# Two transformer blocks: gated hybrid attention, product-key experts, stick-breaking and latent attention

A Trainium2 kernel in Tile, and a series of changes to it. Each change is traced through the code, then its result is given.

The kernel keeps activations transposed in SBUF as a high and a low F32R part, and each projection runs three matmuls per 128-row slice into a PSUM tile that another engine reads out. Weights stream through the shared tags `wr`, `wh` and `wl`, and `gemv_T` computes seven of the modulation vectors, in slots 2 to 8 of `modT`, with vector-engine multiply-adds and a matmul against `ones`. The first block runs gated linear and neighbourhood attention, then routes tokens to experts: three token blocks go through a dense loop over all expert groups, and the fourth gathers its rows by indirect DMA. The second block runs stick-breaking and latent attention, gates and merges them, and adds the result to `xt`. Pools with a fixed number of slots per tag, together with dependencies tracked tile by tile, order the engines.

## The inputs

The reference program's inputs, by name, type and shape:

~~~text
x: float32 [1, 512, 1024]
c: float32 [1, 1024]
ctx: float32 [1, 256, 1024]
c_ctx: float32 [1024]
w_mod: float32 [1, 1024, 6144]
b_mod: float32 [1, 6144]
norm1: float32 [1, 1024]
norm2: float32 [1, 1024]
w_in: float32 [1, 1024, 4096]
w_out: float32 [1, 1024, 1024]
na_rpb: float32 [1, 8, 15, 31]
hg_lb: float32 [2, 2, 512]
hg_norm: float32 [1, 512]
peer_wq: float32 [1, 1024, 2048]
peer_keys: float32 [1, 8, 2, 128, 128]
peer_u: float32 [1, 16384, 1024]
peer_v: float32 [1, 16384, 1024]
norm_f: float32 [1024]
c_2: float32 [1, 1024]
positions_2: int32 [1, 512]
w_ada_2: float32 [1, 1024, 3072]
b_ada_2: float32 [1, 3072]
norm_gain_2: float32 [1, 1024]
w_in_2: float32 [1, 1024, 5280]
q_norm_gain_2: float32 [1, 384]
w_uq_2: float32 [1, 384, 768]
kv_norm_gain_2: float32 [1, 256]
w_ukv_2: float32 [1, 256, 1024]
w_branch_a_2: float32 [1, 512, 1024]
w_branch_b_2: float32 [1, 512, 1024]
w_out_2: float32 [1, 1024, 1024]
final_norm_gain_2: float32 [1024]
~~~

## The kernel

This version passes the check below. Parts that the changes do not touch are left out, as marked.

~~~python
import math
from contextlib import ExitStack
import numpy as np
import concourse.bass as bass
import concourse.tile as tile
from concourse import mybir
from concourse.masks import make_identity
F32 = mybir.dt.float32
I32 = mybir.dt.int32
U32 = mybir.dt.uint32
AF = mybir.ActivationFunctionType
OP = mybir.AluOpType
AX = mybir.AxisListType
PSUM = bass.MemoryType.PSUM
P = 128
T = 512
L = 256
TC = T + L
D = 1024
KT = D // P
NB = T // P
EPS = 1e-6
NEG = -1e30
GW = 256
NA_W = ((0, 2), (0, 3), (1, 3), (2, 2))
def _cols(w, width=GW):
    k, n = w.shape
    return w.reshape(k // P, P, n // width, width).transpose(2, 1, 0, 3).reshape(n // width, P, (k // P) * width)
def _pcol(v):
    v = v.reshape(-1, v.shape[-1])
    return v.reshape(v.shape[0], -1, P).transpose(2, 0, 1).reshape(P, -1)
# ... lines 32 to 52 left out
def layout(i):
# ... lines 54 to 93 left out
    rope[64:, 0] = np.tile(inv, 4)
    rope[64:, 1] = np.tile(np.concatenate([-np.ones(16), np.ones(16)]), 2)
# ... lines 96 to 101 left out
    cm = np.zeros((P, T), np.float32)
    cm[:, 384:] = np.where(t > s, np.float32(NEG), np.float32(0))
    f["cmask"] = cm
    f["smask"] = np.concatenate([t >= s, t < s], axis=1).astype(np.float32)
    return {k: np.ascontiguousarray(v) for k, v in f.items()}
F32R = mybir.dt.float32r
DRAM = bass.MemoryType.DRAM
BF16 = mybir.dt.bfloat16
NDENSE = 3
NS = 8
NSP = 56
GR = 1
LAST = 4
def program(tc, a, out, tap=None):
    nc = tc.nc
    V, S, G, PE, DMA = nc.vector, nc.scalar, nc.gpsimd, nc.tensor, nc.sync
    top = ExitStack()
    def pool(es, name, bufs=1, space=None, side=None):
        kw = dict(name=name, bufs=bufs)
        if space is not None:
            kw["space"] = space
        if side is not None:
            kw["side"] = side
        if space is not DRAM:
            kw["reuse_waits"] = "tile"
        return es.enter_context(tc.tile_pool(**kw))
    def raw(t, off, dims):
        return bass.AP(tensor=t.tensor, offset=t.offset + off, ap=[t.ap[0]] + [list(d) for d in dims])
    def dbg(name, t):
        if tap is not None and name in tap:
            DMA.dma_start(tap[name], t)
# ... lines 133 to 135 left out
    ident = cp.tile([P, P], F32, name="ident")
    make_identity(nc, ident)
    ones = cp.tile([P, P], F32, name="ones")
    V.memset(ones, 1.0)
    mhalf = cp.tile([P, 1], F32, name="mhalf")
    V.memset(mhalf, -0.5)
    vecs = cp.tile([P, 117], F32, name="vecs")
    n1T, ng2T, bmT, baT, qgT, kgT, lbT, n2T = (
        vecs[:, x:y] for x, y in ((0, 8), (8, 16), (16, 64), (64, 88), (88, 91), (91, 93), (93, 109), (109, 117)))
    cs = cp.tile([P, KT, 3], F32, name="cs")
    DMA.dma_start(cs.rearrange("p a b -> p (a b)"), a["cs"])
    DMA.dma_start(vecs, a["vecs"])
    def mm(ps, lhs, rhs, first=True, last=True):
        PE.matmul(ps, lhs, rhs, start=first, stop=last)
    class Split:
        def __init__(self, hi, lo):
            self.hi, self.lo = hi, lo
    class Chunks:
        def __init__(self, n):
            self.t = [None] * n
        def __getitem__(self, ix):
            return self.t[ix[1]][:, ix[2]]
    def split(src, hi, lo, ehi=None, elo=None):
        (ehi or S.copy)(hi, src)
        (elo or G.tensor_tensor)(lo, src, hi.bitcast(F32), op=OP.subtract)
    def wload(name, j, k=KT):
        his, los = [], []
        for k0 in range(0, k, 4):
            n = min(4, k - k0)
            r = wpool["w"].tile([P, 4, GW], F32, name="wr")[:, :n, :]
            DMA.dma_start(r.rearrange("p k n -> p (k n)"), a[name][j][:, k0 * GW:(k0 + n) * GW])
            hi = wpool["w"].tile([P, 4, GW], F32R, name="wh")[:, :n, :]
            lo = wpool["w"].tile([P, 4, GW], F32R, name="wl")[:, :n, :]
            split(r, hi, lo)
            his += [hi[:, i, :] for i in range(n)]
            los += [lo[:, i, :] for i in range(n)]
        return Split(his, los)
    def wload_raw(name, j, k=KT):
        res = []
        for k0 in range(0, k, 4):
            n = min(4, k - k0)
            r = wpool["w"].tile([P, 4, GW], F32, name="wr")[:, :n, :]
            DMA.dma_start(r.rearrange("p k n -> p (k n)"), a[name][j][:, k0 * GW:(k0 + n) * GW])
            res += [r[:, i, :] for i in range(n)]
        return res
    def proj_T(ps, w, m0, m, x, n0, n, k=KT):
        ms, ns = slice(m0, m0 + m), slice(n0, n0 + n)
        for kt in range(k):
            mm(ps[:m, :n], w.hi[kt][:, ms], x.hi[:, kt, ns], kt == 0, False)
            mm(ps[:m, :n], w.hi[kt][:, ms], x.lo[:, kt, ns], False, False)
            mm(ps[:m, :n], w.lo[kt][:, ms], x.hi[:, kt, ns], False, kt == k - 1)
    def proj_N(ps, x, t0, w, n=GW, k=KT):
        ts = slice(t0, t0 + P)
        for kt in range(k):
            mm(ps[:, :n], x.hi[:, kt, ts], w.hi[kt][:, :n], kt == 0, False)
            mm(ps[:, :n], x.hi[:, kt, ts], w.lo[kt][:, :n], False, False)
            mm(ps[:, :n], x.lo[:, kt, ts], w.hi[kt][:, :n], False, kt == k - 1)
    def rsqrt_mean(dst, ss, n):
        w = ss.shape[-1]
        V.tensor_scalar(dst, ss, 1.0 / n, EPS, op0=OP.mult, op1=OP.add)
        G.tensor_tensor(dst, dst, mhalf.to_broadcast([P, w]), op=OP.pow)
    def rstd_of(src, scr):
        ss = sm.tile([P, 1], F32, name="ss")
        S.activation(scr, src, AF.Square, accum_out=ss)
        r = sm.tile([P, 1], F32, name="rstd")
        rsqrt_mean(r, ss, D)
        return r
    csil = cp.tile([P, KT, 2], F32, name="csil")
    S.activation(csil, cs[:, :, 0:2], AF.Sigmoid)
    V.tensor_mul(csil, csil, cs[:, :, 0:2])
    modT = cp.tile([P, 9, KT], F32, name="modT")
    def gemv_T(pl, ps_pool, wname, part, vec, slot, bias, tag="pm"):
        acc = pl.tile([P, D], F32, name="acc", bufs=1)
        for hf in range(4):
            sl = acc[:, hf * GW:(hf + 1) * GW]
            for k0 in (0, 4):
                w = pl.tile([P, 4, GW], F32, name="wg", bufs=2)
                DMA.dma_start(w.rearrange("p k n -> p (k n)"), a[wname][4 * part + hf][:, k0 * GW:(k0 + 4) * GW])
                for i in range(4):
                    kt = k0 + i
                    if kt == 0:
                        V.tensor_scalar_mul(sl, w[:, i, :], vec(kt))
                    else:
                        V.scalar_tensor_tensor(sl, w[:, i, :], vec(kt), sl, op0=OP.mult, op1=OP.add)
        ps = ps_pool.tile([P, 512], F32, name=tag)[:, :2 * KT].rearrange("p (k o) -> p k o", o=2)
        for kt in range(KT):
            mm(ps[:, kt, :], acc[:, kt * P:(kt + 1) * P], ones[:, 0:2])
        V.tensor_add(modT[:, slot, :], ps[:, :, 0], bias)
    def bcast(ps_pool, dst, colT):
        for hf in range(2):
            ps = ps_pool.tile([P, 512], F32, name="pm")
            for k in range(4):
                mm(ps[:, k * P:(k + 1) * P], colT[:, 4 * hf + k:4 * hf + k + 1].to_broadcast([P, P]), ident)
            S.copy(dst[:, hf * 512:(hf + 1) * 512], ps)
    def to_hT(srcs, x, off, A_, B_, tp, stg):
        n = len(srcs) * P
        for kt in range(KT):
            ps = tp.tile([P, 512], F32, name="tp")
            for j, s_ in enumerate(srcs):
                PE.transpose(ps[:, j * P:(j + 1) * P], s_[:, kt * P:(kt + 1) * P], ident)
            t = stg.tile([P, 512], F32, name="hf", bufs=2)
            S.activation(t[:, :n], ps[:, :n], AF.Identity, bias=B_[:, kt:kt + 1], scale=A_[:, kt:kt + 1])
            split(t[:, :n], x.hi[:, kt, off:off + n], x.lo[:, kt, off:off + n], V.tensor_copy, V.tensor_tensor)
    eY = ExitStack()
    yp = pool(eY, "yT", side="right")
    yT = yp.tile([P, KT, T], F32, name="yT")
# ... lines 242 to 246 left out
    hT = Split(hp.tile([P, KT, TC], F32R, name="hTh"), hp.tile([P, KT, TC], F32R, name="hTl"))
    with ExitStack() as es:
# ... lines 249 to 251 left out
        for b in range(NB):
            t = st.tile([P, D], F32, name="xin", bufs=4)
            DMA.dma_start(t, a["x"][b * P:(b + 1) * P, :])
            xs.append(t)
        mrow = st.tile([2, 2 * D], F32, name="mrow", bufs=1)
        for q in range(4):
            ps = pg.tile([P, 512], F32, name=f"pg{q % 2}")
# ... lines 259 to 263 left out
        for b in range(2):
            t = st.tile([P, D], F32, name="xin", bufs=4) if False else st.tile([P, D], F32, name="cin", bufs=2)
            DMA.dma_start(t, a["ctx"][b * P:(b + 1) * P, :])
            xs.append(t)
        pt = pg.tile([P, 2 * KT, 2], F32, name="pt")
        for j in range(2 * KT):
            PE.transpose(pt[:, j, :], mrow[0:2, j * P:(j + 1) * P], ident[0:2, 0:2])
        mx = [cp.tile([P, 2 * KT], F32, name=f"mx{v}") for v in range(2)]
# ... lines 272 to 274 left out
        for t in xs:
            scr = st.tile([P, D], F32, name="scr", bufs=2)
# ... lines 277 to 280 left out
    cosT = cp.tile([P, T], F32, name="cosT")
    with ExitStack() as eh:
        st = pool(eh, "ropes", 1)
        po32 = st.tile([P, T], I32, name="po32")
        DMA.dma_start(po32[64:P], a["pos"].to_broadcast([64, T]))
        rp = st.tile([P, 2], F32, name="rp")
        DMA.dma_start(rp, a["rope"])
        ang = st.tile([P, T], F32, name="ang")
# ... lines 289 to 292 left out
        PIB = 3.1415925
        for lo_, hi_, sh in ((96, P, 0.0), (64, 96, 0.25)):
            nf = st.tile([P, T], F32, name="nf")[lo_:hi_]
            ni = st.tile([P, T], I32, name="ni")[lo_:hi_]
# ... lines 297 to 312 left out
    kT = kvp.tile([P, 4, TC], F32, name="kT")
    vp = kvp.tile([P, 6, 512], F32, name="vp")
    lb0 = cp.tile([P, 8], F32, name="lb0")
    lb1 = cp.tile([P, 8], F32, name="lb1")
    z0, z1 = lbT[:, 0:8], lbT[:, 8:16]
    lm = sm.tile([P, 8], F32, name="lbm")
# ... lines 319 to 327 left out
    with ExitStack() as es:
        gp = pool(es, "gla")
        g2 = pool(es, "gla2", 2)
        lev = gp.tile([P, 7, P], I32, name="lev")
# ... lines 332 to 334 left out
        for p in range(2):
            Fs = [g2.tile([P, 2, TC], F32, name="F") for _ in range(2)]
            for d in range(2):
                w = wload("w_in", 8 + 2 * d + p)
                for h in range(2):
                    F_ = Fs[h]
                    for n0, n in ((0, T), (T, L)):
                        ps = pm.tile([P, 512], F32, name="pm")
# ... lines 343 to 348 left out
            for h in range(2):
                ps = pm.tile([P, 512], F32, name="pm")
                proj_T(ps, w, h * P, P, hT, 0, T)
                Qr = g2.tile([P, T], F32, name="Qr")
# ... lines 353 to 355 left out
            vn = gp.tile([P, 6, GW], F32, name="vn")
            w = wload("w_in", 12 + p)
            for t in range(6):
                ps = pm.tile([P, 512], F32, name="pm")
                proj_N(ps, hT, t * P, w)
                S.copy(vn[:, t, :], ps[:, :GW])
            hgnB = gp.tile([P, GW], F32, name="hgnB")
            DMA.dma_start(hgnB, a["hgn"][:, p * GW:(p + 1) * GW].to_broadcast([P, GW]))
            gs = gp.tile([P, NB, GW], F32, name="gs")
            w = wload("w_in", 14 + p)
            for t in range(NB):
                ps = pm.tile([P, 512], F32, name="pm")
# ... lines 368 to 371 left out
            for h in range(2):
                F_, Qr = Fs[h], Qrs[h]
                vh = vn[:, :, h * P:(h + 1) * P]
                K_ = g2.tile([P, 2, TC], F32, name="K")
                Q_ = g2.tile([P, 2, T], F32, name="Q")
# ... lines 377 to 379 left out
                A_ = g2.tile([P, NB, P], F32, name="A")
                K0 = g2.tile([P, T], F32, name="Kx")
                V.tensor_add(K0, K_[:, 0, :T], K_[:, 1, :T])
                ps = pA.tile([P, NB, P], F32, name="pA")
# ... lines 384 to 388 left out
                for k in range(7):
                    h_ = 1 << k
                    b2 = 2 * h_
                    Kx = g2.tile([P, T], F32, name="Kx")
# ... lines 393 to 396 left out
                    ps = pA.tile([P, NB, P], F32, name="pA")
# ... lines 398 to 406 left out
                    tn = gp.tile([P, 2, nt // 2], F32, name=f"tot{k}")
# ... lines 408 to 412 left out
                St = gp.tile([P, 2, NB, P], F32, name="St")
                for d in range(2):
                    chunks = [4, 5] + ([0, 1, 2] if d == 0 else [3, 2, 1])
                    kn = g2.tile([P, 5, P], F32, name="kn")
                    ps = pA.tile([P, NB, P], F32, name="pA")
                    ps2 = pA.tile([P, NB, P], F32, name="pA")
# ... lines 419 to 422 left out
                    ps = pA.tile([P, NB, P], F32, name="pA")
# ... lines 424 to 432 left out
                ss = sm.tile([P, NB], F32, name="hss")
                rs = sm.tile([P, NB], F32, name="hrs")
                scr = gp.tile([P, P], F32, name="hscr")
                po = pO.tile([P, NB, P], F32, name="pO")
# ... lines 437 to 444 left out
                yn = gp.tile([P, NB, P], F32, name="yn")
                for c in range(NB):
                    V.scalar_tensor_tensor(yn[:, c, :], po[:, c, :], rs[:, c:c + 1], gs[:, c, h * P:(h + 1) * P], op0=OP.mult, op1=OP.mult)
                ps = tp.tile([P, 512], F32, name="tp")
# ... lines 449 to 451 left out
    for j in range(2):
        w = wload("w_in", 4 + j)
        cs_ = slice(j * GW, (j + 1) * GW)
        for t in range(6):
            ps = pm.tile([P, 512], F32, name="pm")
# ... lines 457 to 460 left out
            vt = kvp.tile([P, GW], F32, name="vt", bufs=2)
# ... lines 462 to 466 left out
    for j in range(2):
        w = wload("w_in", 2 + j)
        for m in range(2):
            ps = pm.tile([P, 512], F32, name="pm")
            proj_T(ps, w, m * P, P, hT, 0, T)
            S.copy(kT[:, 2 * j + m, :T].rearrange("p (b r c) -> p b r c", r=8, c=16), ps.rearrange("p (r b c) -> p b r c", b=4, c=16))
            ps = pm.tile([P, 512], F32, name="pm")
            proj_T(ps, w, m * P, P, hT, T, L)
            S.copy(kT[:, 2 * j + m, T:], ps[:, :L])
    with ExitStack() as es:
        np_ = pool(es, "na")
        n2 = pool(es, "na2", 2)
        gv = pool(es, "gemv")
        qT = np_.tile([P, 4, T], F32, name="qT")
        for j in range(2):
            w = wload("w_in", j)
            for m in range(2):
                ps = pm.tile([P, 512], F32, name="pm")
                proj_T(ps, w, m * P, P, hT, 0, T)
                S.mul(qT[:, 2 * j + m, :].rearrange("p (b r c) -> p b r c", r=8, c=16), ps.rearrange("p (r b c) -> p b r c", b=4, c=16), 0.125)
        for part in (2, 3, 4, 5):
            gemv_T(gv, pm, "w_mod", part, lambda kt: csil[:, kt, 0:1], part, bmT[:, part * 8:part * 8 + 8])
        V.scalar_tensor_tensor(modT[:, 4, :], modT[:, 4, :], 1.0, n2T, op0=OP.add, op1=OP.mult)
        pS = pool(es, "pS", 1, PSUM)
        pV = pool(es, "pV", 1, PSUM)
        off = [0, 512, 1152, 1792, 2304]
        for hp2 in range(4):
            pv = pV.tile([P, 4, P], F32, name="pv")
            for hh in range(2):
                h = 2 * hp2 + hh
                bt = n2.tile([P, 2304], F32, name="nab")
                DMA.dma_start(bt, a["nab"][h])
                qh = qT[hh * 64:(hh + 1) * 64, hp2, :]
                kh = kT[hh * 64:(hh + 1) * 64, hp2, :]
                for qb in range(4):
                    k0, nk = NA_W[qb]
                    nw = nk * P
                    n = nw + L
                    ps = pS.tile([P, 1024], F32, name="pS")
                    q_ = qh[:, qb * P:(qb + 1) * P]
                    mm(ps[:, 512 - nw:512], q_, kh[:, k0 * P:k0 * P + nw])
                    mm(ps[:, 512:512 + L], q_, kh[:, T:])
                    sc = n2.tile([P, 640], F32, name="sc", bufs=3)
                    mx_ = sm.tile([P, 1], F32, name="mx")
                    V.tensor_tensor_reduce(out=sc[:, :n], in0=ps[:, 512 - nw:512 + L], in1=bt[:, off[qb]:off[qb + 1]], scale=1.0, scalar=NEG, op0=OP.add, op1=OP.max, accum_out=mx_)
                    V.tensor_scalar_mul(mx_, mx_, -1.0)
                    sum_ = sm.tile([P, 1], F32, name="sum")
                    S.activation(sc[:, :n], sc[:, :n], AF.Exp, bias=mx_, accum_out=sum_)
                    V.reciprocal(sum_, sum_)
                    V.tensor_scalar_mul(sc[:, :n], sc[:, :n], sum_)
                    pT = n2.tile([P, 5, P], F32, name="pT")
                    for g0 in range(0, nk + 2, 3):
                        m = min(3, nk + 2 - g0)
                        pt = tp.tile([P, 512], F32, name="tp")
                        for j in range(m):
                            PE.transpose(pt[:, j * P:(j + 1) * P], sc[:, (g0 + j) * P:(g0 + j + 1) * P], ident)
                        eng = S.copy if g0 == 0 else V.tensor_copy
                        eng(pT[:, g0:g0 + m, :].rearrange("p a b -> p (a b)"), pt[:, :m * P])
                    for j in range(nk + 2):
                        kt = k0 + j if j < nk else 4 + j - nk
                        mm(pv[hh * 64:(hh + 1) * 64, qb, :], vp[:, kt, h * 64:(h + 1) * 64], pT[:, j, :], j == 0, j == nk + 1)
            S.copy(yT[:, hp2, :].rearrange("p (r b c) -> p b r c", b=4, c=16), pv.rearrange("p b (r c) -> p b r c", c=16))
    dbg("yT", yT)
    eH.close()
    ND = NDENSE
    nd = ND * P
    dpx = pool(top, "dramx", 1, DRAM)
    x1d = dpx.tile([NB, P, D], F32, name="x1d")
# ... lines 535 to 537 left out
    h2T = Split(hq.tile([P, KT, T], F32R, name="h2h"), hq.tile([P, KT, T], F32R, name="h2l"))
    eM = ExitStack()
    dp = pool(eM, "dram", 1, DRAM)
    gd = dp.tile([32, P, ND * 4, P], F32, name="gd")
    sd = dp.tile([NSP, P, ND * P], F32, name="sd")
    mp = pool(eM, "mid")
    gt2T = modT[:, 5, :]
    h2g = {b: mp.tile([P, D], F32, name=f"h2_{b}") for b in range(ND, NB)}
    idx = {b: mp.tile([P, P], I32, name=f"idx{b}") for b in range(ND, NB)}
    gate = {b: mp.tile([P, P], F32, name=f"gate{b}") for b in range(ND, NB)}
    selT = [mp.tile([P, 3, P], F32, name=f"selT{b}") for b in range(ND)]
    ior = mp.tile([P, P], F32, name="ior")
    def h2_of(b, x):
        t = h2g[b] if b in h2g else st.tile([P, D], F32, name="h2t")
        r = rstd_of(x, t)
        V.scalar_tensor_tensor(t, x, r, A2, op0=OP.mult, op1=OP.mult)
        V.tensor_add(t, t, B2)
        c0 = b * P
        for g in range(2):
            ps = tp.tile([P, 4, P], F32, name="tp")
            for k in range(4):
                kt = 4 * g + k
                PE.transpose(ps[:, k, :], t[:, kt * P:(kt + 1) * P], ident)
            hi, lo = (x_[:, 4 * g:4 * g + 4, c0:c0 + P] for x_ in (h2T.hi, h2T.lo))
            S.copy(hi, ps)
            V.tensor_tensor(lo, ps, hi.bitcast(F32), op=OP.subtract)
    with ExitStack() as es:
        st = pool(es, "stage2", 2)
        tp = pool(es, "tp2a", 2, PSUM)
        pm = pool(es, "pm2a", 3, PSUM)
        A2 = st.tile([P, D], F32, name="A2", bufs=1)
        B2 = st.tile([P, D], F32, name="B2", bufs=1)
        bcast(pm, A2, modT[:, 4, :])
        bcast(pm, B2, modT[:, 3, :])
        yS = Split(st.tile([P, KT, T], F32R, name="yh", bufs=1), st.tile([P, KT, T], F32R, name="yl", bufs=1))
        gt1 = st.tile([P, D], F32, name="gt1", bufs=1)
        bcast(pm, gt1, modT[:, 2, :])
        xt = [st.tile([P, D], F32, name=f"x{b}", bufs=1) for b in range(NB)]
        for b in range(NB):
            DMA.dma_start(xt[b], a["x"][b * P:(b + 1) * P, :])
        for kt in range(KT):
            split(yT[:, kt, :], yS.hi[:, kt, :], yS.lo[:, kt, :], S.copy, V.tensor_tensor)
        for j in range(4):
            w = wload("w_out", j)
            sl = slice(j * GW, (j + 1) * GW)
            for b in range(NB):
                ps = pm.tile([P, 512], F32, name="pm")
                proj_N(ps, yS, b * P, w)
                t = st.tile([P, GW], F32, name="t1")
                V.tensor_mul(t, ps[:, :GW], gt1[:, sl])
                V.tensor_add(xt[b][:, sl], xt[b][:, sl], t)
        for b in range(NB):
            DMA.dma_start(x1d[b], xt[b])
            dbg(f"x1_{b}", xt[b])
            h2_of(b, xt[b])
    eY.close()
    sbuf = pool(eM, "sbufS", NS)
    pS = pool(eM, "pS3", 2, PSUM)
    eR = ExitStack()
    tp = pool(eR, "tp2", 1, PSUM)
    pm = pool(eR, "pm2", 2, PSUM)
    rb = pool(eR, "routeb")
    r2 = rb
    keysT = rb.tile([P, 16, P], F32, name="keysT")
    DMA.dma_start(keysT.rearrange("p a b -> p (a b)"), a["keysT"])
    ior32 = rb.tile([P, P], I32, name="ior32")
    G.iota(ior32, pattern=[[1, P]], base=0, channel_multiplier=0)
    V.tensor_copy(ior, ior32)
    iob = rb.tile([P, 16, 16], BF16, name="iob")
    V.tensor_copy(iob, ior[:, :16, None].to_broadcast([P, 16, 16]))
    zer = rb.tile([P, P], F32, name="zer")
    V.memset(zer, 0.0)
    def top16(src, w, val, pos):
        t = r2.tile([P, P], F32, name="mr", bufs=2)[:, :w]
        V.max(val[:, 0:8], src)
        V.max_index(pos[:, 0:8], val[:, 0:8], src)
        V.match_replace(t, val[:, 0:8], src, -3e38)
        V.max(val[:, 8:16], t)
        V.max_index(pos[:, 8:16], val[:, 8:16], t)
    REG = ((0, 1, 16, 0), (1, 3, 8, 16), (4, 4, 4, 40), (8, 8, 1, 56))
    def routing(b, sc):
        sv = r2.tile([P, 16, 16], F32, name="sv", bufs=2)
        si = r2.tile([P, 16, 16], U32, name="si", bufs=2)
        for j in range(16):
            top16(sc[:, j, :], P, sv[:, j, :], si[:, j, :])
        sif = r2.tile([P, 8, 2, 16], BF16, name="sif")
        V.tensor_copy(sif.rearrange("p a b c -> p (a b) c"), si)
        cand = r2.tile([P, 8, 64], F32, name="cand")
# ... lines 626 to 630 left out
        tv = r2.tile([P, 8, 16], F32, name="tv")
        ti = r2.tile([P, 8, 16], U32, name="ti")
# ... lines 633 to 636 left out
        for lim in (16, 40, 56):
            m_ = rb.tile([P, P], U32, name=f"msk{lim}")
            V.tensor_scalar(m_, tp_, lim, None, op0=OP.is_ge)
            ms.append(m_)
        ab = r2.tile([P, 2, P], F32, name="ab")
        V.memset(ab[:, 0], 0.0)
        V.tensor_copy(ab[:, 1], tp_)
        for i, (sh, sub, msk) in enumerate(((3, 1.0, 7), (2, 6.0, 3))):
            u = rb.tile([P, P], U32, name="du")
            f_ = rb.tile([P, P], F32, name="df")
# ... lines 647 to 649 left out
            u = rb.tile([P, P], U32, name="du")
            f_ = rb.tile([P, P], F32, name="df")
# ... lines 652 to 654 left out
        f_ = rb.tile([P, P], F32, name="df")
# ... lines 656 to 658 left out
        abb = r2.tile([P, 2, 8, 16], BF16, name="abb")
        V.tensor_copy(abb.rearrange("p s h k -> p s (h k)"), ab)
        sel = []
        for s_ in range(2):
            eq = r2.tile([P, 8, 16, 16], BF16, name="eq", bufs=2)
# ... lines 664 to 667 left out
            t = r2.tile([P, 8, 16], F32, name=f"sel{s_}")
            V.tensor_tensor(t, eq[:, :, 0, :], eq[:, :, 1, :], op=OP.add)
            sel.append(t.rearrange("p a b -> p (a b)"))
        tm = r2.tile([P, 8, 16], F32, name="tm")
        V.tensor_tensor(tm, tv, tv[:, :, 0:1].to_broadcast([P, 8, 16]), op=OP.subtract)
        S.activation(tm, tm, AF.Exp)
        ts_ = r2.tile([P, 8], F32, name="ts")
        V.reduce_sum(ts_, tm, axis=AX.X)
        V.reciprocal(ts_, ts_)
        gt_ = gate[b] if b in gate else r2.tile([P, P], F32, name="gt_")
        V.tensor_tensor(gt_.rearrange("p (h k) -> p h k", k=16), tm, ts_[:, :, None].to_broadcast([P, 8, 16]), op=OP.mult)
        if b in idx:
            V.scalar_tensor_tensor(sel[0], sel[0], 128.0, sel[1], op0=OP.mult, op1=OP.add)
            V.tensor_copy(idx[b], sel[0])
        else:
            ps = tp.tile([P, 4, P], F32, name="tp")
            for j, t in enumerate((sel[0], sel[1], gt_)):
                PE.transpose(ps[:, j, :], t, ident)
            S.copy(selT[b], ps[:, :3, :])
    scs = [rb.tile([P, 16, P], F32, name=f"rsc{i}") for i in range(NB)]
    for j in range(8):
        qT = r2.tile([P, 2, T], F32, name="pqT", bufs=2)
        w = wload("wq", j)
        for m in range(2):
            ps = pm.tile([P, 512], F32, name="pm")
            proj_T(ps, w, m * P, P, h2T, 0, T)
            S.copy(qT[:, m, :], ps)
        for i in range(NB):
            ps = pm.tile([P, 512], F32, name="pm")
# ... lines 697 to 699 left out
    for b in reversed(range(NB)):
        routing(b, scs[b])
    eR.close()
    def s_part(e, elo=None):
        u_ = wpool["w"].tile([P, KT, P], F32, name="wr")
        DMA.dma_start(u_.rearrange("p a b -> p (a b)"), a["uT"][e])
        hi = wpool["w"].tile([P, KT, P], F32R, name="wh")
        lo = wpool["w"].tile([P, KT, P], F32R, name="wl")
        split(u_, hi, lo, S.copy, elo)
        ps = pS.tile([P, 512], F32, name="pS3")
        for kt in range(KT):
# ... lines 711 to 713 left out
        r = sbuf.tile([P, nd], F32, name="S")
# ... lines 715 to 717 left out
    nfB = ug.tile([P, D], F32, name="nfB")
    DMA.dma_start(nfB, a["rows"][0:1, :].to_broadcast([P, D]))
    gt2 = ug.tile([P, D], F32, name="gt2")
    eU = ExitStack()
    up = pool(eU, "uv", 4)
    acc = {b: ug.tile([P, D], F32, name=f"pacc{b}") for b in range(ND, NB)}
    dts = {b: ug.tile([P, P], F32, name=f"dts{b}") for b in range(ND, NB)}
    scr = ug.tile([P, D], F32, name="pscr")
    for b in acc:
        V.memset(acc[b], 0.0)
    GRP = 2
    def gather(b, j0):
        tl = []
        for j in range(j0, j0 + GRP):
            uv = up.tile([P, 2 * D], F32, name="uv")
            G.indirect_dma_start(out=uv, out_offset=None, in_=a["uv"], in_offset=bass.IndirectOffsetOnAxis(ap=idx[b][:, j:j + 1], axis=0))
            V.scalar_tensor_tensor(scr, uv[:, :D], 1.0, h2g[b], op0=OP.mult, op1=OP.mult, accum_out=dts[b][:, j:j + 1])
            tl.append(uv)
        ds_ = dts[b][:, j0:j0 + GRP]
        S.activation(ds_, ds_, AF.Gelu)
        V.tensor_mul(ds_, ds_, gate[b][:, j0:j0 + GRP])
        for j in range(j0, j0 + GRP):
            V.scalar_tensor_tensor(acc[b], tl[j - j0][:, D:], dts[b][:, j:j + 1], acc[b], op0=OP.mult, op1=OP.add)
    todo = [(b, j0) for b in range(ND, NB) for j0 in range(0, P, GRP)]
    prog = [0]
    def run_gather(upto):
        for k in range(prog[0], min(upto, len(todo))):
            gather(*todo[k])
        prog[0] = max(prog[0], upto)
    with ExitStack() as es:
# ... lines 748 to 750 left out
        for b in range(ND):
            i1_, i2_, g_ = (selT[b][:, k, :] for k in range(3))
            for tg in range(4):
                stg = gg.tile([P, P, 32], F32, name="stg")
                for t8 in range(0, 32, 8):
# ... lines 756 to 758 left out
                    Rh = oh.tile([P, 8, P], F32, name="Rh")
                    ri = V.tensor_tensor(Rh, iob8, bc(i1_), op=OP.is_equal)
                    Lq = oh.tile([P, 8, P], F32, name="Lq")
# ... lines 762 to 768 left out
                    for t4 in range(0, 8, 4):
                        ps = pG.tile([P, 4, P], F32, name="pG")
# ... lines 771 to 791 left out
    with ExitStack() as es:
        d2 = pool(eU, "dense2", 2)
        tail = []
        def v_part(bl, z):
            n, Wh, Wl, vh, vl = z
            for b in bl:
                bs = slice(b * P, (b + 1) * P)
                for hf in range(2):
                    hs = slice(hf * 512, (hf + 1) * 512)
                    mm(po[b, hf], Wh[:, bs], vh[:, hs], n == 0, False)
                    mm(po[b, hf], Wh[:, bs], vl[:, hs], False, False)
                    mm(po[b, hf], Wl[:, bs], vh[:, hs], False, n == P - 1)
        ada = pool(eU, "ada")
        pO = pool(es, "pO3", 1, PSUM)
        po = {(b, hf): pO.tile([P, 512], F32, name=f"po{b}_{hf}") for b in range(ND) for hf in range(2)}
        Gt = None
        for n, e in enumerate(order):
# ... lines 809 to 811 left out
            if e < NSP:
                Ss[e] = d2.tile([P, nd], F32, name="Sr")
                DMA.dma_start(Ss[e], sd[e])
            if e % 4 == 0:
                Gt = d2.tile([P, ND * 4, 4, 32], F32, name="Gt")
                DMA.dma_start(Gt.rearrange("p a b c -> p (a b c)"), gd[e // 4].rearrange("p a b -> p (a b)"))
            v_ = wpool["w"].tile([P, D], F32, name="wr")
            DMA.dma_start(v_, a["uv"][e * P:(e + 1) * P, D:])
            vh = wpool["w"].tile([P, D], F32R, name="wh")
            vl = wpool["w"].tile([P, D], F32R, name="wl")
            split(v_, vh, vl)
            W = d2.tile([P, nd], F32, name="W")
            Sv = Ss.pop(e)
            wi = V.tensor_mul(W.rearrange("p (a c) -> p a c", c=32), Sv.rearrange("p (a c) -> p a c", c=32), Gt[:, :, e % 4, :])
            Wh = d2.tile([P, nd], F32R, name="Wh", bufs=LAST)
            Wl = d2.tile([P, nd], F32R, name="Wl", bufs=LAST)
# ... lines 828 to 833 left out
            if n == 40:
                for hf in range(2):
                    ps = pS.tile([P, 512], F32, name="pS3")
                    for k in range(4):
                        mm(ps[:, k * P:(k + 1) * P], gt2T[:, 4 * hf + k:4 * hf + k + 1].to_broadcast([P, P]), ident)
                    S.copy(gt2[:, hf * 512:(hf + 1) * 512], ps)
            if n in (50, 70, 90):
                part = (n - 50) // 20
                gemv_T(ada, pS, "w_ada", part, lambda kt: cs[:, kt, 2:3], 6 + part, baT[:, part * 8:part * 8 + 8], "pS3")
        V.scalar_tensor_tensor(modT[:, 7, :], modT[:, 7, :], 1.0, ng2T, op0=OP.add, op1=OP.mult)
        for b in range(ND):
            for z in tail:
                v_part((b,), z)
        eU.close()
        xp = pool(top, "x", side="right")
        uf = pool(es, "uvf")
        xt = [xp.tile([P, D], F32, name=f"x{b}") for b in range(NB)]
        for b in list(range(ND, NB)) + list(range(ND)):
            DMA.dma_start(xt[b], x1d[b])
            t = uf.tile([P, D], F32, name="fin", bufs=2)
            if b < ND:
# ... lines 855 to 863 left out
            t = uf.tile([P, D], F32, name="xs3", bufs=2)
            r = rstd_of(xt[b], t)
            V.tensor_scalar_mul(t, xt[b], r)
            for g in range(2):
                ps = pS.tile([P, 512], F32, name="pS3").rearrange("p (k c) -> p k c", k=4)
                hf = uf.tile([P, 4, P], F32, name="hf", bufs=2)
# ... lines 870 to 876 left out
    with ExitStack() as es:
        bp = pool(es, "b2")
        hT = h2T
        smask = bp.tile([P, 2, P], F32, name="smask")
        DMA.dma_start(smask.rearrange("p a b -> p (a b)"), a["smask"])
        cmask = bp.tile([P, T], F32, name="cmask")
        DMA.dma_start(cmask, a["cmask"])
        oa = Split(bp.tile([P, 4, T], F32R, name="oah"), Chunks(4))
        obp = pool(es, "ob", side="right")
        ob = Split(obp.tile([P, 4, T], F32R, name="obh"), Chunks(4))
        eL = ExitStack()
        lp = pool(eL, "lat", side="right")
        cq = Split(lp.tile([P, 3, T], F32R, name="cqh"), Chunks(3))
        ck = Split(lp.tile([P, 2, T], F32R, name="ckh"), Chunks(2))
        kpe = lp.tile([P, T], F32, name="kpe")
# ... lines 892 to 895 left out
        def silu_proj(pool_, wname, j0):
            res = []
            for j in range(2):
                w = wload(wname, j0 + j)
                for m in range(2):
                    ps = pm.tile([P, 512], F32, name="pm")
                    proj_T(ps, w, m * P, P, hT, 0, T)
                    z = pool_.tile([P, T], F32, name="z", bufs=5)
                    S.activation(z, ps, AF.Sigmoid)
                    V.tensor_mul(z, z, ps)
                    res.append(z)
            return res
        def gate_out(pv, z, pool_, o, c):
            V.tensor_mul(z, pv.rearrange("p a b -> p (a b)"), z)
            o.lo.t[c] = pool_.tile([P, T], F32R, name="z", bufs=5)
            split(z, o.hi[:, c, :], o.lo.t[c], S.copy, V.tensor_tensor)
        def finish(pool_, pr, qb, nkt, pv, hh, vt, h):
            pT = pool_.tile([P, 4, P], F32, name="pT")
            pt = tp.tile([P, 512], F32, name="tp")
            for j in range(nkt):
                PE.transpose(pt[:, j * P:(j + 1) * P], pr[:, j * P:(j + 1) * P], ident)
            eng = S.copy if qb % 2 else V.tensor_copy
            eng(pT.rearrange("p a b -> p (a b)")[:, :nkt * P], pt[:, :nkt * P])
            for j in range(nkt):
                mm(pv[hh * 64:(hh + 1) * 64, qb, :], vt[:, j, h * 64:(h + 1) * 64], pT[:, j, :], j == 0, j == nkt - 1)
        def rope_into(dst, ps):
            t = lp.tile([P, T], F32, name="ropet")
            V.tensor_mul(dst[64:96], ps[64:96], cosT[64:96])
            V.tensor_mul(t[64:96], ps[96:P], cosT[96:P])
            V.tensor_add(dst[64:96], dst[64:96], t[64:96])
        with ExitStack() as eB:
            sp = pool(eB, "sb")
            qT = sp.tile([P, 4, T], F32, name="bqT")
            kT = sp.tile([P, 4, T], F32, name="bkT")
            vn = sp.tile([P, 4, 512], F32, name="bvn")
            zero = sp.tile([P, 1], F32, name="zero")
            V.memset(zero, 0.0)
            for j in range(2):
                w = wload("w_sb", 4 + j)
                for t in list(range(ND, NB)) + list(range(ND)):
                    ps = pm.tile([P, 512], F32, name="pm")
                    proj_N(ps, hT, t * P, w)
                    S.copy(vn[:, t, j * GW:(j + 1) * GW], ps[:, :GW])
            for j in (0, 2, 1, 3):
                w = wload("w_sb", j)
                for m in range(2):
                    ps = pm.tile([P, 512], F32, name="pm")
# ... lines 943 to 949 left out
            for hp2 in range(4):
                pv = pV.tile([P, 4, P], F32, name="pv")
                for hh in range(2):
                    h = 2 * hp2 + hh
                    for qb in range(NB):
                        n = (qb + 1) * P
                        ps = pS.tile([P, 512], F32, name="pS")
                        mm(ps[:, :n], qT[hh * 64:(hh + 1) * 64, hp2, qb * P:(qb + 1) * P], kT[hh * 64:(hh + 1) * 64, hp2, :n])
                        be = bb.tile([P, T], F32, name="be")
                        om = bb.tile([P, T], F32, name="om")
                        ex = bb.tile([P, T + 8], F32, name="ex")
                        S.activation(be[:, :n], ps[:, :n], AF.Sigmoid)
                        S.activation(om[:, :n], ps[:, :n], AF.Sigmoid, scale=-1.0)
                        V.tensor_tensor(om[:, n - P:n], om[:, n - P:n], smask[:, 0, :], op=OP.max)
                        V.tensor_tensor(be[:, n - P:n], be[:, n - P:n], smask[:, 1, :], op=OP.mult)
                        V.memset(ex[:, n:n + 1], 1.0)
                        V.tensor_tensor_scan(raw(ex, n - 1, ((-1, n),)), raw(om, n - 1, ((-1, n),)), zero[:, 0:1].to_broadcast([P, n]), 1.0, op0=OP.mult, op1=OP.add)
                        V.tensor_mul(be[:, :n], be[:, :n], ex[:, 1:n + 1])
                        finish(bb, be, qb, qb + 1, pv, hh, vn, h)
                gate_out(pv, za[hp2], bp, oa, hp2)
        cr = []
        for j in range(3):
            w = wload("w_lat", j)
            for m in range(2):
                ps = pm.tile([P, 512], F32, name="pm")
                proj_T(ps, w, m * P, P, hT, 0, T)
                if 2 * j + m < 5:
                    t = lp.tile([P, T], F32, name="cr", bufs=6)
                    S.copy(t, ps)
                    cr.append(t)
                else:
                    rope_into(kpe, ps)
        for c0, n, gain, dst in ((0, 3, qgT, cq), (3, 2, kgT, ck)):
            ps = pm.tile([P, 512], F32, name="pm")
            for c in range(n):
                sq = lp.tile([P, T], F32, name="ropet")
                S.activation(sq, cr[c0 + c], AF.Square)
                for b in range(NB):
                    mm(ps[:, 8 * c + 2 * b:8 * c + 2 * b + 2], sq[:, b * P:(b + 1) * P], ones[:, 0:2])
            ssq = lp.tile([P, 8], F32, name="ssq")
            V.tensor_copy(ssq, ps[:, 0:8])
            for c in range(1, n):
                V.tensor_tensor(ssq, ssq, ps[:, 8 * c:8 * c + 8], op=OP.add)
            rc = lp.tile([P, 8], F32, name="rc")
            rsqrt_mean(rc, ssq, n * P)
            rb_ = pm.tile([P, 512], F32, name="pm")
            for b in range(NB):
                mm(rb_[:, b * P:(b + 1) * P], rc[:, 2 * b:2 * b + 1].to_broadcast([P, P]), ident)
            for c in range(n):
                t = cr[c0 + c]
                V.scalar_tensor_tensor(t, t, gain[:, c:c + 1], rb_, op0=OP.mult, op1=OP.mult)
                dst.lo.t[c] = lp.tile([P, T], F32R, name="cr", bufs=6)
                split(t, dst.hi[:, c, :], dst.lo.t[c])
# ... lines 1003 to 1005 left out
        qm = ml.tile([P, 8, T], F32, name="qm")
        km = ml.tile([P, 8, T], F32, name="km")
        vm = ml.tile([P, 4, 512], F32, name="vm")
        for j in range(2):
            w = wload("w_uk", j, 2)
            for m in range(2):
                h = 4 * j + 2 * m
                ps = pm.tile([P, 512], F32, name="pm")
# ... lines 1014 to 1017 left out
        for j in range(4):
            w = wload("w_uq", j, 3)
            for m in range(2):
                h = 2 * j + m
                ps = pm.tile([P, 512], F32, name="pm")
# ... lines 1023 to 1025 left out
        for j in range(2):
            w = wload("w_uv", j, 2)
            for t in range(NB):
                ps = pm.tile([P, 512], F32, name="pm")
# ... lines 1030 to 1033 left out
        ga = gap_.tile([P, KT, T], F32, name="ga")
        with ExitStack() as em:
            mb = pool(em, "mlab", 2)
            SC = 1.0 / math.sqrt(96)
            for hp2 in range(4):
                pv = pV.tile([P, 4, P], F32, name="pv")
                for hh in range(2):
                    h = 2 * hp2 + hh
                    for qb in range(NB):
                        n = (qb + 1) * P
                        ps = pS.tile([P, 512], F32, name="pS")
                        mm(ps[:, :n], qm[0:96, h, qb * P:(qb + 1) * P], km[0:96, h, :n])
                        pr = mb.tile([P, T], F32, name="pr")
                        mx_ = sm.tile([P, 1], F32, name="mx")
                        V.tensor_tensor_reduce(out=pr[:, :n], in0=ps[:, :n], in1=cmask[:, T - n:], scale=1.0, scalar=NEG, op0=OP.add, op1=OP.max, accum_out=mx_)
                        V.tensor_scalar_mul(mx_, mx_, -SC)
                        sum_ = sm.tile([P, 1], F32, name="sum")
# ... lines 1051 to 1056 left out
        for j in range(4):
            w = wload("w_gate", 2 + j)
            for m in range(2):
                ps = pm.tile([P, 512], F32, name="pm")
                proj_T(ps, w, m * P, P, hT, 0, T)
                S.copy(ga[:, 2 * j + m, :], ps)
        with ExitStack() as ef:
            fp = pool(ef, "fin", 2)
            gateB = fp.tile([P, D], F32, name="gateB", bufs=1)
            bcast(pm, gateB, modT[:, 8, :])
            mg = Split(fp.tile([P, KT, T], F32R, name="mgh", bufs=1), fp.tile([P, KT, T], F32R, name="mgl", bufs=1))
            for j in range(4):
                wg = wload("w_gate", 6 + j)
                gb = []
                for m in range(2):
                    c = 2 * j + m
                    ps = pm.tile([P, 512], F32, name="pm")
                    proj_T(ps, wg, m * P, P, hT, 0, T)
                    g = fp.tile([P, T], F32, name="gb")
# ... lines 1076 to 1078 left out
                for wn, o, gs in (("w_a", oa, [ga[:, 2 * j, :], ga[:, 2 * j + 1, :]]), ("w_b", ob, gb)):
                    wy = wload(wn, j, 4)
                    for m in range(2):
                        ps = pm.tile([P, 512], F32, name="pm")
# ... lines 1083 to 1088 left out
            fnB = fp.tile([P, D], F32, name="fnB", bufs=1)
            DMA.dma_start(fnB, a["rows"][1:2, :].to_broadcast([P, D]))
            def o2(b, j, w):
                ps = pm.tile([P, 512], F32, name="pm")
                proj_N(ps, mg, b * P, w)
                t = fp.tile([P, GW], F32, name="t1")
                sl = slice(j * GW, (j + 1) * GW)
                V.tensor_mul(t, ps[:, :GW], gateB[:, sl])
                V.tensor_add(xt[b][:, sl], xt[b][:, sl], t)
# ... lines 1098 to 1102 left out
            for b in range(NB):
                o2(b, 3, w)
                scr = fp.tile([P, D], F32, name="fscr", bufs=1)
# ... lines 1106 to 1110 left out
def kernel(**inputs):
# ... lines 1112 to 1116 left out
    for name, arr in host.items():
        arrays[f"in_{name}_dram"] = arr
        args[name] = nc.dram_tensor(f"in_{name}_dram", arr.shape, mybir.dt.from_np(arr.dtype), kind="ExternalInput").ap()
    out = nc.dram_tensor("out_0_dram", (T, D), F32, kind="ExternalOutput").ap()
# ... lines 1121 to 1125 left out
~~~

## The check

Each version is built for the chip and then run in the instruction-level simulator with its race detector on. The run must end, and the outputs must be finite and agree with the reference within bounds. A version can fail by a data race (a PSUM bank conflict among them), a semaphore race, a deadlock, NaN or inf, wrong values, a read of memory that it has not written, or a refusal by the build. The simulator fills memory that was never written with NaN and refuses most reads of bytes that still belong to an earlier tile. Tile gives a tile its slot at its first write; tiles of one tag take their slots in the order in which the code first writes them, while other ready work may be reordered; a deadlock over slots is found when the kernel is built.

## Change 1, to the kernel above

~~~diff
--- before.py
+++ after.py
@@ -680,7 +680,7 @@
             V.scalar_tensor_tensor(sel[0], sel[0], 128.0, sel[1], op0=OP.mult, op1=OP.add)
             V.tensor_copy(idx[b], sel[0])
         else:
-            ps = tp.tile([P, 4, P], F32, name="tp")
+            ps = tp.tile([P, 512], F32, name="tp").rearrange("p (k c) -> p k c", k=4)
             for j, t in enumerate((sel[0], sel[1], gt_)):
                 PE.transpose(ps[:, j, :], t, ident)
             S.copy(selT[b], ps[:, :3, :])
@@ -697,6 +697,12 @@
             for m in range(2):
                 mm(ps[:, m * P:(m + 1) * P], qT[:, m, i * P:(i + 1) * P], keysT[:, 2 * j + m, :])
             S.copy(scs[i][:, 2 * j:2 * j + 2, :].rearrange("p a b -> p (a b)"), ps[:, :GW])
+        if j == 1:
+            gemv_T(rb, tp, "w_mod", 5, lambda kt: csil[:, kt, 0:1], 5, bmT[:, 40:48], "tp")
+        elif j % 2:
+            part = j // 2 - 1
+            gemv_T(rb, tp, "w_ada", part, lambda kt: cs[:, kt, 2:3], 6 + part, baT[:, part * 8:part * 8 + 8], "tp")
+    V.scalar_tensor_tensor(modT[:, 7, :], modT[:, 7, :], 1.0, ng2T, op0=OP.add, op1=OP.mult)
     for b in reversed(range(NB)):
         routing(b, scs[b])
     eR.close()
@@ -801,7 +807,6 @@
                     mm(po[b, hf], Wh[:, bs], vh[:, hs], n == 0, False)
                     mm(po[b, hf], Wh[:, bs], vl[:, hs], False, False)
                     mm(po[b, hf], Wl[:, bs], vh[:, hs], False, n == P - 1)
-        ada = pool(eU, "ada")
         pO = pool(es, "pO3", 1, PSUM)
         po = {(b, hf): pO.tile([P, 512], F32, name=f"po{b}_{hf}") for b in range(ND) for hf in range(2)}
         Gt = None
@@ -837,10 +842,6 @@
                     for k in range(4):
                         mm(ps[:, k * P:(k + 1) * P], gt2T[:, 4 * hf + k:4 * hf + k + 1].to_broadcast([P, P]), ident)
                     S.copy(gt2[:, hf * 512:(hf + 1) * 512], ps)
-            if n in (50, 70, 90):
-                part = (n - 50) // 20
-                gemv_T(ada, pS, "w_ada", part, lambda kt: cs[:, kt, 2:3], 6 + part, baT[:, part * 8:part * 8 + 8], "pS3")
-        V.scalar_tensor_tensor(modT[:, 7, :], modT[:, 7, :], 1.0, ng2T, op0=OP.add, op1=OP.mult)
         for b in range(ND):
             for z in tail:
                 v_part((b,), z)
@@ -992,14 +993,14 @@
                 V.tensor_tensor(ssq, ssq, ps[:, 8 * c:8 * c + 8], op=OP.add)
             rc = lp.tile([P, 8], F32, name="rc")
             rsqrt_mean(rc, ssq, n * P)
-            rb_ = pm.tile([P, 512], F32, name="pm")
+            rb_ = pS.tile([P, 512], F32, name="pS")
             for b in range(NB):
                 mm(rb_[:, b * P:(b + 1) * P], rc[:, 2 * b:2 * b + 1].to_broadcast([P, P]), ident)
             for c in range(n):
                 t = cr[c0 + c]
                 V.scalar_tensor_tensor(t, t, gain[:, c:c + 1], rb_, op0=OP.mult, op1=OP.mult)
                 dst.lo.t[c] = lp.tile([P, T], F32R, name="cr", bufs=6)
-                split(t, dst.hi[:, c, :], dst.lo.t[c])
+                split(t, dst.hi[:, c, :], dst.lo.t[c], S.copy, V.tensor_tensor)
         zb = silu_proj(obp, "w_gate", 0)
         eM2 = ExitStack()
         ml = pool(eM2, "mla")
~~~

The change moves the three `w_ada` `gemv_T` calls and the `ng2T` scaling of `modT` slot 7 into the routing stage, repeats the `w_mod` part 5 call there, puts `rb_` in `pS`, and moves a split's subtraction to the vector engine. Two things are to be checked: whether `routeb` has room for `acc` and `wg`, and whether the single `tp` slot is released between its successive users.

In `routeb`, `acc` is `[P, D]` F32, 4 KiB a partition with one buffer, and `wg` is 4 KiB with two: 12 KiB more. The pool's printed tiles, with `scs` 32 KiB and `keysT`, `pqT` and `eq` 8 KiB each, sum to 72 KiB, so 84 KiB. Beside the same `h2T`, `mid` and `sbufS`, the kernel's dense stage holds `uv` 32, the `ug` tiles 16.5, `dense2` 30 and `ada` 12: 90.5 KiB. The new load stays below that.

`tp2` has one slot. Each `gemv_T` fills it with eight matmuls, and `V.tensor_add(modT[:, slot, :], ps[:, :, 0], bias)` reads it last, needing nothing later than those matmuls. Calls at `j` 1, 3, 5 and 7 free it in turn; blocks 2, 1 and 0 then end their use with `S.copy(selT[b], ps[:, :3, :])`.

The calls write slots 5, 6, 7 and 8, ahead of the slot 7 scaling and of `bcast(pm, gateB, modT[:, 8, :])`. `rb_` is written after `ssq` has consumed its sums, and the vector engine forms the same difference.

Verdict: it passes the check.

Result: the version passed the check.

## Change 2, to the kernel above

~~~diff
--- before.py
+++ after.py
@@ -484,7 +484,7 @@
                 ps = pm.tile([P, 512], F32, name="pm")
                 proj_T(ps, w, m * P, P, hT, 0, T)
                 S.mul(qT[:, 2 * j + m, :].rearrange("p (b r c) -> p b r c", r=8, c=16), ps.rearrange("p (r b c) -> p b r c", b=4, c=16), 0.125)
-        for part in (2, 3, 4, 5):
+        for part in (2, 3, 4):
             gemv_T(gv, pm, "w_mod", part, lambda kt: csil[:, kt, 0:1], part, bmT[:, part * 8:part * 8 + 8])
         V.scalar_tensor_tensor(modT[:, 4, :], modT[:, 4, :], 1.0, n2T, op0=OP.add, op1=OP.mult)
         pS = pool(es, "pS", 1, PSUM)
@@ -498,7 +498,7 @@
                 DMA.dma_start(bt, a["nab"][h])
                 qh = qT[hh * 64:(hh + 1) * 64, hp2, :]
                 kh = kT[hh * 64:(hh + 1) * 64, hp2, :]
-                for qb in range(4):
+                for qb in (0, 1, 3, 2):
                     k0, nk = NA_W[qb]
                     nw = nk * P
                     n = nw + L
~~~

The change takes part 5 out of the `w_mod` loop over `gemv_T` and visits the query blocks of the neighbourhood attention in the order 0, 1, 3, 2. Two things are to be checked: whether each `qb` still uses its own columns of `bt` and its own block of `pv`, and whether `modT[:, 5, :]` is written before `gt2T` is read.

`NA_W[qb]` gives `nk` as 2, 3, 3, 2, so `n` is 512, 640, 640, 512, which are the steps of `off = [0, 512, 1152, 1792, 2304]`. The query columns, `bt[:, off[qb]:off[qb + 1]]` and `pv[hh * 64:(hh + 1) * 64, qb, :]` are all indexed by `qb` itself. Every block keeps its own columns whatever the order of visits.

`gemv_T` stores through `V.tensor_add(modT[:, slot, :], ps[:, :, 0], bias)`. The loop passes `part` as `slot`, so it now fills 2, 3 and 4. The dense loop passes `6 + part` and fills 6, 7 and 8, and `mrow`, `[2, 2 * D]`, has room for parts 0 and 1. Slot 5 has lost its writer, while `gt2T = modT[:, 5, :]` is only a view of it.

At `n == 40` the matmul takes `gt2T[:, 4 * hf + k:4 * hf + k + 1].to_broadcast([P, P])` as an operand. `modT` owns its memory through its other slots, so the build accepts the read, and the eight columns it reaches were never stored. On a chip leftover bytes would enter `gt2`.

Verdict: it reads memory that it has not written, or goes out of bounds.

Result: the version read memory that it had not written, or went out of bounds.

~~~text
RuntimeError: Attempt to read data for sbuf tensor modT_77 (id: 12) accessed memory that's uninitialized
~~~

## Change 3, to the kernel above

~~~diff
--- before.py
+++ after.py
@@ -801,7 +801,6 @@
                     mm(po[b, hf], Wh[:, bs], vh[:, hs], n == 0, False)
                     mm(po[b, hf], Wh[:, bs], vl[:, hs], False, False)
                     mm(po[b, hf], Wl[:, bs], vh[:, hs], False, n == P - 1)
-        ada = pool(eU, "ada")
         pO = pool(es, "pO3", 1, PSUM)
         po = {(b, hf): pO.tile([P, 512], F32, name=f"po{b}_{hf}") for b in range(ND) for hf in range(2)}
         Gt = None
@@ -837,10 +836,6 @@
                     for k in range(4):
                         mm(ps[:, k * P:(k + 1) * P], gt2T[:, 4 * hf + k:4 * hf + k + 1].to_broadcast([P, P]), ident)
                     S.copy(gt2[:, hf * 512:(hf + 1) * 512], ps)
-            if n in (50, 70, 90):
-                part = (n - 50) // 20
-                gemv_T(ada, pS, "w_ada", part, lambda kt: cs[:, kt, 2:3], 6 + part, baT[:, part * 8:part * 8 + 8], "pS3")
-        V.scalar_tensor_tensor(modT[:, 7, :], modT[:, 7, :], 1.0, ng2T, op0=OP.add, op1=OP.mult)
         for b in range(ND):
             for z in tail:
                 v_part((b,), z)
~~~

The change removes the `ada` pool, the three `w_ada` calls of `gemv_T` in the dense loop, and the scaling of `modT[:, 7, :]` by `ng2T`. Two things are to be checked: whether slots 6, 7 and 8 of `modT` are written before their later readers, such as the `bcast` into `gateB`, and whether the remaining `pS3` tiles still get their slots in order.

`gemv_T` stores through `V.tensor_add(modT[:, slot, :], ps[:, :, 0], bias)`, and `modT` has nine slots. The three removed calls passed `6 + part` for parts 0, 1 and 2. The remaining `w_mod` loop passes parts 2 to 5, and `mrow`, `[2, 2 * D]`, has room for parts 0 and 1. That accounts for no slot above 5; slots 6, 7 and 8 have lost their writer.

A reader stays: `bcast(pm, gateB, modT[:, 8, :])` hands `colT[:, 4 * hf + k:4 * hf + k + 1].to_broadcast([P, P])` to a matmul. The tile owns memory because other slots are written, so the build finds nothing to refuse and no write to wait for. The operand is eight columns per partition that were never stored, a read of unwritten memory; on a chip the output gate would be leftover bytes.

The `pS3` pool has two slots. The two tiles at `n == 40` are each released by `S.copy(gt2[:, hf * 512:(hf + 1) * 512], ps)`. Taking three users out of the sequence leaves the others in the same order, so this place holds.

Verdict: it reads memory that it has not written, or goes out of bounds.

Result: the version read memory that it had not written, or went out of bounds.

~~~text
RuntimeError: Attempt to read data for sbuf tensor modT_77 (id: 12) accessed memory that's uninitialized
~~~

## Change 4, to the kernel above

~~~diff
--- before.py
+++ after.py
@@ -586,16 +586,16 @@
                 t = st.tile([P, GW], F32, name="t1")
                 V.tensor_mul(t, ps[:, :GW], gt1[:, sl])
                 V.tensor_add(xt[b][:, sl], xt[b][:, sl], t)
-        for b in range(NB):
-            DMA.dma_start(x1d[b], xt[b])
-            dbg(f"x1_{b}", xt[b])
-            h2_of(b, xt[b])
+                if j == 3:
+                    DMA.dma_start(x1d[b], xt[b])
+                    dbg(f"x1_{b}", xt[b])
+                    h2_of(b, xt[b])
     eY.close()
     sbuf = pool(eM, "sbufS", NS)
     pS = pool(eM, "pS3", 2, PSUM)
     eR = ExitStack()
     tp = pool(eR, "tp2", 1, PSUM)
-    pm = pool(eR, "pm2", 2, PSUM)
+    pm = pool(eR, "pm2", 4, PSUM)
     rb = pool(eR, "routeb")
     r2 = rb
     keysT = rb.tile([P, 16, P], F32, name="keysT")
~~~

The change stores `x1d[b]` and calls `h2_of` for each block inside the `w_out` loop at `j == 3`, and gives `pm2` four buffers in place of two. Two things are to be checked: whether all four column groups of `xt[b]` are final when `x1d` and `h2_of` read it, and whether `pS3`, `tp2` and `pm2` fit together in the PSUM banks.

Each `V.tensor_add(xt[b][:, sl], xt[b][:, sl], t)` adds one group of `GW` = 256 columns, and `j` is the outer loop. At `j == 3` groups 0, 1 and 2 of every block belong to earlier trips, and the add of group 3 stands directly above the new `if`. All 4 × 256 = 1024 columns therefore precede the store to `x1d[b]` and `h2_of` in the code, and the tracked dependencies make both reads wait for them. `h2_of` takes its slots from `tp2a`, `h2t` and `sm`, while the loop holds `w`, `pm2a` and `t1`, so neither waits on a slot that the other keeps.

The Trainium skill's PSUM page gives eight banks of 2 KiB per partition. `pS3` takes two, `tp2` one and `pm2` four: seven. `tp2a` and `pm2a` are closed with `es` before these open. No older pool holds a bank either: with `eM` still open, the dense stage fits `pS3` at two and the six `po` tiles, exactly eight. Four buffers fit.

Verdict: it passes the check.

Result: the version passed the check.

## Change 5, on top of change 1

This one passes the check and is taken as given; later changes start from it.

~~~diff
--- before.py
+++ after.py
@@ -108,7 +108,7 @@
 DRAM = bass.MemoryType.DRAM
 BF16 = mybir.dt.bfloat16
 NDENSE = 3
-NS = 8
+NS = 10
 NSP = 56
 GR = 1
 LAST = 4
@@ -484,7 +484,7 @@
                 ps = pm.tile([P, 512], F32, name="pm")
                 proj_T(ps, w, m * P, P, hT, 0, T)
                 S.mul(qT[:, 2 * j + m, :].rearrange("p (b r c) -> p b r c", r=8, c=16), ps.rearrange("p (r b c) -> p b r c", b=4, c=16), 0.125)
-        for part in (2, 3, 4, 5):
+        for part in (2, 3, 4):
             gemv_T(gv, pm, "w_mod", part, lambda kt: csil[:, kt, 0:1], part, bmT[:, part * 8:part * 8 + 8])
         V.scalar_tensor_tensor(modT[:, 4, :], modT[:, 4, :], 1.0, n2T, op0=OP.add, op1=OP.mult)
         pS = pool(es, "pS", 1, PSUM)
@@ -498,28 +498,30 @@
                 DMA.dma_start(bt, a["nab"][h])
                 qh = qT[hh * 64:(hh + 1) * 64, hp2, :]
                 kh = kT[hh * 64:(hh + 1) * 64, hp2, :]
-                for qb in range(4):
+                for qb in (0, 1, 3, 2):
                     k0, nk = NA_W[qb]
                     nw = nk * P
                     n = nw + L
-                    ps = pS.tile([P, 1024], F32, name="pS")
+                    ps = pS.tile([P, 1024 if nk == 3 else 512], F32, name=f"pS{nk}")
+                    b0 = 512 - nw if nk == 3 else 0
                     q_ = qh[:, qb * P:(qb + 1) * P]
-                    mm(ps[:, 512 - nw:512], q_, kh[:, k0 * P:k0 * P + nw])
-                    mm(ps[:, 512:512 + L], q_, kh[:, T:])
+                    mm(ps[:, b0:b0 + nw], q_, kh[:, k0 * P:k0 * P + nw])
+                    mm(ps[:, b0 + nw:b0 + n], q_, kh[:, T:])
                     sc = n2.tile([P, 640], F32, name="sc", bufs=3)
                     mx_ = sm.tile([P, 1], F32, name="mx")
-                    V.tensor_tensor_reduce(out=sc[:, :n], in0=ps[:, 512 - nw:512 + L], in1=bt[:, off[qb]:off[qb + 1]], scale=1.0, scalar=NEG, op0=OP.add, op1=OP.max, accum_out=mx_)
+                    V.tensor_tensor_reduce(out=sc[:, :n], in0=ps[:, b0:b0 + n], in1=bt[:, off[qb]:off[qb + 1]], scale=1.0, scalar=NEG, op0=OP.add, op1=OP.max, accum_out=mx_)
                     V.tensor_scalar_mul(mx_, mx_, -1.0)
                     sum_ = sm.tile([P, 1], F32, name="sum")
                     S.activation(sc[:, :n], sc[:, :n], AF.Exp, bias=mx_, accum_out=sum_)
                     V.reciprocal(sum_, sum_)
-                    V.tensor_scalar_mul(sc[:, :n], sc[:, :n], sum_)
+                    dg = n2.tile([P, P], F32, name="dg")
+                    V.tensor_scalar_mul(dg, ident, sum_)
                     pT = n2.tile([P, 5, P], F32, name="pT")
                     for g0 in range(0, nk + 2, 3):
                         m = min(3, nk + 2 - g0)
                         pt = tp.tile([P, 512], F32, name="tp")
                         for j in range(m):
-                            PE.transpose(pt[:, j * P:(j + 1) * P], sc[:, (g0 + j) * P:(g0 + j + 1) * P], ident)
+                            mm(pt[:, j * P:(j + 1) * P], sc[:, (g0 + j) * P:(g0 + j + 1) * P], dg)
                         eng = S.copy if g0 == 0 else V.tensor_copy
                         eng(pT[:, g0:g0 + m, :].rearrange("p a b -> p (a b)"), pt[:, :m * P])
                     for j in range(nk + 2):
@@ -554,7 +556,7 @@
         V.tensor_add(t, t, B2)
         c0 = b * P
         for g in range(2):
-            ps = tp.tile([P, 4, P], F32, name="tp")
+            ps = tp.tile([P, 512], F32, name="tp").rearrange("p (k c) -> p k c", k=4)
             for k in range(4):
                 kt = 4 * g + k
                 PE.transpose(ps[:, k, :], t[:, kt * P:(kt + 1) * P], ident)
@@ -586,16 +588,16 @@
                 t = st.tile([P, GW], F32, name="t1")
                 V.tensor_mul(t, ps[:, :GW], gt1[:, sl])
                 V.tensor_add(xt[b][:, sl], xt[b][:, sl], t)
-        for b in range(NB):
-            DMA.dma_start(x1d[b], xt[b])
-            dbg(f"x1_{b}", xt[b])
-            h2_of(b, xt[b])
+                if j == 3:
+                    DMA.dma_start(x1d[b], xt[b])
+                    dbg(f"x1_{b}", xt[b])
+                    h2_of(b, xt[b])
     eY.close()
     sbuf = pool(eM, "sbufS", NS)
     pS = pool(eM, "pS3", 2, PSUM)
     eR = ExitStack()
     tp = pool(eR, "tp2", 1, PSUM)
-    pm = pool(eR, "pm2", 2, PSUM)
+    pm = pool(eR, "pm2", 4, PSUM)
     rb = pool(eR, "routeb")
     r2 = rb
     keysT = rb.tile([P, 16, P], F32, name="keysT")
@@ -968,8 +970,8 @@
                         V.tensor_mul(be[:, :n], be[:, :n], ex[:, 1:n + 1])
                         finish(bb, be, qb, qb + 1, pv, hh, vn, h)
                 gate_out(pv, za[hp2], bp, oa, hp2)
-        cr = []
-        for j in range(3):
+        cr = {}
+        for j in reversed(range(3)):
             w = wload("w_lat", j)
             for m in range(2):
                 ps = pm.tile([P, 512], F32, name="pm")
@@ -977,11 +979,11 @@
                 if 2 * j + m < 5:
                     t = lp.tile([P, T], F32, name="cr", bufs=6)
                     S.copy(t, ps)
-                    cr.append(t)
+                    cr[2 * j + m] = t
                 else:
                     rope_into(kpe, ps)
-        for c0, n, gain, dst in ((0, 3, qgT, cq), (3, 2, kgT, ck)):
-            ps = pm.tile([P, 512], F32, name="pm")
+        for c0, n, gain, dst in ((3, 2, kgT, ck), (0, 3, qgT, cq)):
+            ps = pS.tile([P, 512], F32, name="pS")
             for c in range(n):
                 sq = lp.tile([P, T], F32, name="ropet")
                 S.activation(sq, cr[c0 + c], AF.Square)
~~~

## Change 6, on top of change 5

~~~diff
--- before.py
+++ after.py
@@ -108,7 +108,7 @@
 DRAM = bass.MemoryType.DRAM
 BF16 = mybir.dt.bfloat16
 NDENSE = 3
-NS = 10
+NS = 8
 NSP = 56
 GR = 1
 LAST = 4
@@ -205,22 +205,21 @@
     V.tensor_mul(csil, csil, cs[:, :, 0:2])
     modT = cp.tile([P, 9, KT], F32, name="modT")
     def gemv_T(pl, ps_pool, wname, part, vec, slot, bias, tag="pm"):
-        acc = pl.tile([P, D], F32, name="acc", bufs=1)
         for hf in range(4):
-            sl = acc[:, hf * GW:(hf + 1) * GW]
+            acc = pl.tile([P, GW], F32, name="acc", bufs=1)
             for k0 in (0, 4):
-                w = pl.tile([P, 4, GW], F32, name="wg", bufs=2)
+                w = wpool["w"].tile([P, 4, GW], F32, name="wr")
                 DMA.dma_start(w.rearrange("p k n -> p (k n)"), a[wname][4 * part + hf][:, k0 * GW:(k0 + 4) * GW])
                 for i in range(4):
                     kt = k0 + i
                     if kt == 0:
-                        V.tensor_scalar_mul(sl, w[:, i, :], vec(kt))
+                        V.tensor_scalar_mul(acc, w[:, i, :], vec(kt))
                     else:
-                        V.scalar_tensor_tensor(sl, w[:, i, :], vec(kt), sl, op0=OP.mult, op1=OP.add)
-        ps = ps_pool.tile([P, 512], F32, name=tag)[:, :2 * KT].rearrange("p (k o) -> p k o", o=2)
-        for kt in range(KT):
-            mm(ps[:, kt, :], acc[:, kt * P:(kt + 1) * P], ones[:, 0:2])
-        V.tensor_add(modT[:, slot, :], ps[:, :, 0], bias)
+                        V.scalar_tensor_tensor(acc, w[:, i, :], vec(kt), acc, op0=OP.mult, op1=OP.add)
+            ps = ps_pool.tile([P, 512], F32, name=tag)[:, :4].rearrange("p (k o) -> p k o", o=2)
+            for k in range(2):
+                mm(ps[:, k, :], acc[:, k * P:(k + 1) * P], ones[:, 0:2])
+            V.tensor_add(modT[:, slot, 2 * hf:2 * hf + 2], ps[:, :, 0], bias[:, 2 * hf:2 * hf + 2])
     def bcast(ps_pool, dst, colT):
         for hf in range(2):
             ps = ps_pool.tile([P, 512], F32, name="pm")
~~~

The change sets `NS` to 8 and makes `gemv_T` load weights through the shared `wr` tag, accumulating and reducing one quarter at a time in a smaller `acc`. Two things are to be checked: whether `wr`, `acc` and the PSUM tag free their slots for each next quarter and each `wload`, and whether the four writes to `modT[:, slot, 2 * hf:2 * hf + 2]` match their weights and `bias`.

Every `wr` user has 1024 F32 per partition: `[P, 4, GW]`, `[P, KT, P]` or `[P, D]`, so the slot size is unchanged at 4 KiB. In `gemv_T` a `wr` tile is read by four vector instructions and then released. In `wload` the two instructions of `split` read it, and the matmuls use only `wh` and `wl`. `acc` has one slot, released by two matmuls; those need a PSUM slot, which an earlier reader, such as `V.tensor_add` of the preceding quarter, releases. That add needs nothing later than its own two matmuls. Every wait points to an earlier quarter, projection or weight load, so no circle forms, even with the single `tp` slot.

Quarter `hf` loads `a[wname][4 * part + hf]`, which holds output columns 256 × `hf` onward, or two groups of 128. The matmul for `k` sums `acc[:, k * P:(k + 1) * P]` over partitions into `ps[:, k, :]`, and this is output group 2 × `hf` + `k`. The add uses `2 * hf:2 * hf + 2` for both `modT` and `bias`. The four writes cover groups 0 to 7 once each, ahead of the slot 4 and slot 7 scalings.

Verdict: it passes the check.

Result: the version passed the check.

## Change 7, on top of change 5

~~~diff
--- before.py
+++ after.py
@@ -521,7 +521,7 @@
                         m = min(3, nk + 2 - g0)
                         pt = tp.tile([P, 512], F32, name="tp")
                         for j in range(m):
-                            mm(pt[:, j * P:(j + 1) * P], sc[:, (g0 + j) * P:(g0 + j + 1) * P], dg)
+                            PE.transpose(pt[:, j * P:(j + 1) * P], sc[:, (g0 + j) * P:(g0 + j + 1) * P], ident)
                         eng = S.copy if g0 == 0 else V.tensor_copy
                         eng(pT[:, g0:g0 + m, :].rearrange("p a b -> p (a b)"), pt[:, :m * P])
                     for j in range(nk + 2):
@@ -556,7 +556,7 @@
         V.tensor_add(t, t, B2)
         c0 = b * P
         for g in range(2):
-            ps = tp.tile([P, 512], F32, name="tp").rearrange("p (k c) -> p k c", k=4)
+            ps = tp.tile([P, 4, P], F32, name="tp")
             for k in range(4):
                 kt = 4 * g + k
                 PE.transpose(ps[:, k, :], t[:, kt * P:(kt + 1) * P], ident)
~~~

The change transposes `sc` with `ident` in place of multiplying it by `dg` in the neighbourhood attention, and declares the `tp` tile of `h2_of` as `[P, 4, P]`. Two things are to be checked: whether that `tp` tile fits the slots and views of its tag, and whether the weights reaching `pv` through `pT` are divided by their row sums.

`[P, 4, P]` in F32 is 4 × 128 × 4 bytes, 2 KiB or one bank, the size of the `[P, 512]` tiles of the tag. The transposes write `ps[:, k, :]` for four values of `k`, and `S.copy(hi, ps)` copies into a view of four columns groups of `P`. The tile fits its slot and its views.

`S.activation(sc[:, :n], sc[:, :n], AF.Exp, bias=mx_, accum_out=sum_)` leaves raw exponentials in `sc`, and `V.reciprocal(sum_, sum_)` inverts their sums. The only line that uses the inverse is `V.tensor_scalar_mul(dg, ident, sum_)`. In the version it starts from, `dg` then entered the matmul; now nothing reads it, and `PE.transpose` with `ident` moves `sc` unscaled.

`pT` is a copy of that, `pv` sums `vp` rows weighted by it, and the move of `pv` into `yT` is a plain `S.copy`. Each query's output is too large by a factor of its row sum. The largest score contributes exp(0) = 1, so that sum lies between 1 and `n`, 512 or 640, and differs by head and query. Everything read is written and finite, yet `yT` carries wrong values into `w_out`.

Verdict: it gives wrong values.

Result: the version gave wrong values.

~~~text
output 0 (1, 512, 1024): relative error 3.815e-01 (under 2e-2 is asked for); farthest at (0, 291, 902): -11.076379776000977 for 16.21957778930664
~~~
